# A change to a kernel

A Trainium2 kernel in Tile for eight cores. Each change is traced through the code before it is run; then its result is given, and at the end why.

## The inputs

From the reference program:

~~~python
D_MODEL = 1024
BATCH = 1
SEQ = 256
DEPTH = 1
CHUNK = 64
N_META = 16
META_PAD = CHUNK - N_META
D_MIX = D_MODEL
GLA_HEADS = 4
GLA_VAL = D_MIX // 2
GLA_DV = GLA_VAL // GLA_HEADS
GLA_KEY = GLA_VAL // 2
GLA_DK = GLA_KEY // GLA_HEADS
GLA_GATE_RANK = 16
GLA_TAU = 16.0
SSD_INNER = D_MIX - GLA_VAL
SSD_HEADDIM = 64
SSD_HEADS = SSD_INNER // SSD_HEADDIM
SSD_GROUPS = 2
SSD_HEADS_PER_GROUP = SSD_HEADS // SSD_GROUPS
SSD_STATE = 128
SSD_CONV = 4
SSD_CONV_CH = SSD_INNER + 2 * SSD_GROUPS * SSD_STATE
IN_SPLITS = (GLA_KEY, GLA_KEY, GLA_VAL, GLA_VAL, GLA_GATE_RANK, SSD_INNER, SSD_CONV_CH, SSD_HEADS)
D_IN_PROJ = sum(IN_SPLITS)
N_EXPERTS = 32
TOP_K = 4
D_FF = D_MODEL
SWIGLU_LIMIT = 7.0
SWIGLU_ALPHA = 1.702
MOE_BLOCK = 256
DEEPNORM_ALPHA = (2.0 * DEPTH) ** 0.25
DEEPNORM_BETA = (8.0 * DEPTH) ** -0.25
LN_EPS = 1e-5
RMS_EPS = 1e-6
kernel_name = "hymba_gla_ssd_deepnorm_moe"
~~~

The reference program's inputs, by name, type and shape, before any split over the cores:

~~~text
x: bfloat16 [1, 256, 1024]
meta_tokens: bfloat16 [16, 1024]
ln_in_g: bfloat16 [1024]
ln_in_b: bfloat16 [1024]
w_in: bfloat16 [1, 1024, 3096]
gla_w_a2: bfloat16 [1, 16, 256]
gla_b_a: bfloat16 [1, 256]
gla_norm_g: bfloat16 [1, 512]
ssd_conv_w: bfloat16 [1, 4, 1024]
ssd_conv_b: bfloat16 [1, 1024]
ssd_dt_bias: bfloat16 [1, 8]
ssd_a_log: bfloat16 [1, 8]
ssd_d: bfloat16 [1, 8]
ssd_norm_g: bfloat16 [1, 512]
w_out: bfloat16 [1, 1024, 1024]
ln1_g: bfloat16 [1, 1024]
ln1_b: bfloat16 [1, 1024]
router_w: bfloat16 [1, 1024, 32]
router_b: bfloat16 [1, 32]
moe_w_gate: bfloat16 [1, 32, 1024, 1024]
moe_w_up: bfloat16 [1, 32, 1024, 1024]
moe_b_gate: bfloat16 [1, 32, 1024]
moe_b_up: bfloat16 [1, 32, 1024]
moe_w_down: bfloat16 [1, 32, 1024, 1024]
moe_b_down: bfloat16 [1, 32, 1024]
ln2_g: bfloat16 [1, 1024]
ln2_b: bfloat16 [1, 1024]
~~~

## The kernel

This version passes the check below. Parts that the changes do not touch are left out, as marked.

~~~python
from concourse import mybir, bass
from concourse.kernels.custom_comms.mesh import tile_mesh_allgather_device, tile_mesh_alltoall_device
M8 = ("core_a", "core_b", "hbm")
M4 = ("core_a", "core_b")
CAP = 64
XC = 128
ALPHA = 2.0 ** 0.25
DEPTH = 4
PARTS = ((0, 512, 64), (512, 256, 32), (768, 256, 32))
def input_shard_spec():
    e = (None, M8, None, None)
    b = (None, M8, None)
    return {
        "moe_w_gate": e, "moe_w_up": e, "moe_w_down": e,
        "moe_b_gate": b, "moe_b_up": b, "moe_b_down": b,
        "gla_w_a2": (None, None, M4), "gla_b_a": (None, M4),
        "ssd_dt_bias": (None, M8), "ssd_a_log": (None, M8), "ssd_d": (None, M8),
    }
def kernel(tc, ins, outs):
    nc = tc.nc
    dt = mybir.dt
    bf, f32 = dt.bfloat16, dt.float32
    AF = mybir.ActivationFunctionType
    OP = mybir.AluOpType
    AX = mybir.AxisListType
    RG = [list(range(8))]
    out = outs[0]
    V, A, PE, G = nc.vector, nc.scalar, nc.tensor, nc.gpsimd
# ... lines 29 to 33 left out
    with contextlib.ExitStack() as es:
# ... lines 35 to 38 left out
        wu = cp.tile([128, 512], bf, name="wu")
        V.memset(wu[:], 0.0)
        eps = cp.tile([128, 2], f32, name="eps")
        V.memset(eps[:, 0:1], 1e-5)
        V.memset(eps[:, 1:2], 1e-6)
        def rstd(o, v, e):
            A.activation(out=o, in_=v, func=AF.Sqrt, bias=e)
            V.reciprocal(out=o, in_=o)
        idb = cp.tile([128, 128], bf, name="idb")
        V.memset(idb[:], 1.0)
        G.affine_select(out=idb[:], in_=idb[:], pattern=[[-1, 128]], compare_op=OP.is_equal, fill=0.0, base=0, channel_multiplier=1)
        onesb = cp.tile([128, 128], bf, name="onesb")
        V.memset(onesb[:], 1.0)
        T = m1.tile([128, 128], f32, name="T")
# ... lines 53 to 55 left out
        T0 = m1.tile([128, 128], f32, name="T0")
        G.affine_select(out=T0[:], in_=T[:], pattern=[[0, 128]], compare_op=OP.is_gt, fill=0.0, base=16, channel_multiplier=-1)
        IND = m1.tile([128, 2, 2], f32, name="IND")
# ... lines 59 to 62 left out
        Ls = cp.tile([128, 128], bf, name="Ls")
        G.affine_select(out=Ls[:], in_=onesb[:], pattern=[[1, 128]], compare_op=OP.is_gt, fill=0.0, base=0, channel_multiplier=-1)
        onesr = m1.tile([128, 272], bf, name="onesr")
        V.memset(onesr[:], 1.0)
        a1 = m1.tile([17, 272], bf, name="a1")
        V.memset(a1[:], 1.0)
        jk0 = cp.tile([128, 2], f32, name="jk0")
        A.activation(out=jk0[:], in_=eps[:], func=AF.Sqrt)
        jkv = cp.tile([128, 8], f32, name="jkv")
        V.memset(jkv[:, ds(pidv, 1)], 0.0)
        psA_cm = tc.psum_pool(name="psA", bufs=1)
        psA = psA_cm.__enter__()
        def ps(shape, d, tag, bufs):
            return psA.tile(shape, d, name=f"ps_{tag}", tag=tag, bufs=bufs)
        def warm(n):
            for _ in range(n):
                p = psA.tile([128, 512], f32, name="ps_warm", tag="ms", bufs=2)
                PE.matmul(out=p[:], lhsT=wu[:, 0:128], rhs=wu[:], start=True, stop=True)
        warm(14)
        x = ins["x"][0]
        grt = cp.tile([128, 1024], bf, name="grt")
        grx = m1.tile([128, 1024], bf, name="grx")
        P0 = cp.tile([16, 128], bf, name="P0")
        P1 = cp.tile([48, 128], bf, name="P1")
        V.memset(P1[:], 0.0)
        xm = m1.tile([16, 1024], bf, name="xm")
        xt = [m1.tile([128, 1024], bf, name=f"xt{t}") for t in range(2)]
# ... lines 90 to 96 left out
        W = m1.tile([128, 8, 658], bf, name="W")
        cA, cK, cQ, cB, cC = 0, 16, 274, 402, 530
        pa, pc = pid // 2, pid // 4
        def wl(col, n, src):
            nc.sync.dma_start(out=W[:, :, col:col + n], in_=win[:, :, src])
            if col >= cK + 64 and n > 1 and tiny:
                pre(tiny.pop(0))
        wt = {}
        stream, small = [], []
        def pre(oi):
            nc.sync.dma_start(out=oi[0], in_=oi[1])
        wl(cA, 16, slice(1536, 1552))
        def wdma(o, i, units=1):
            d = nc.sync.dma_start(out=o, in_=i)
            queued = 0
            for p, u in reversed(stream):
                if queued >= DEPTH - 1:
                    tc.add_manual_dep(d.ins, p.ins.name, mybir.DependencyInfo(mybir.DependencyClass.Sync, mybir.DependencyReason.DATA), reason="bound the queue")
                    break
                queued += u
            stream.append((d, units))
            if len(stream) > 2:
                for _ in range(units):
                    if small:
                        pre(small.pop(0))
        G4 = cp.tile([8, 64], bf, name="G4")
        Wo = cp.tile([128, 8, 128], bf, name="Wo")
        wo = ins["w_out"][0]
        rwf = cp.tile([128, 8, 32], bf, name="rwf")
        gb8 = cp.tile([128, 2, 8], bf, name="gb8")
        rws = cp.tile([128, 33], bf, name="rws")
        rbb = cp.tile([128, 32], bf, name="rbb")
        Bg = cp.tile([64, 128], bf, name="Bg")
        Bd = cp.tile([128, 1024], bf, name="Bd")
        for i, v in enumerate((ins["ln_in_g"], ins["ln_in_b"], ins["ln1_g"], ins["ln1_b"])):
            v = v[:] if len(v.shape) == 1 else v[0]
            small.append((G4[2 * i:2 * i + 1, :], v[ds(pid * 64, 64)].unsqueeze(0)))
            small.append((G4[2 * i + 1:2 * i + 2, :].rearrange("o (h c) -> o h c", h=2), v[512:1024].rearrange("(h q) -> h q", h=2)[:, ds(pid * 32, 32)].unsqueeze(0)))
        for u in range(2):
            for c0, _, w in PARTS:
                lo = c0 // 8
                small.append((Wo[64 * u:64 * u + 64, :, lo:lo + w], wo[512 * u:512 * u + 512, ds(pid * w + c0, w)].rearrange("(r p) c -> p r c", p=64)))
        gate0 = wp.tile([128, 8192], bf, name="wgate", tag="w")
        wdma(gate0[:, 0:2048].rearrange("p (k c) -> p k c", k=2), ins["moe_w_gate"][0, 0, 0:256, :].rearrange("(k p) c -> p k c", p=128), 2)
        for c0, _, w in PARTS:
            lo = c0 // 8
            small.append((rws[lo:lo + w, 0:32], ins["router_w"][0][ds(pid * w + c0, w), :]))
            small.append((rws[lo:lo + w, 32:33], ins["ln1_g"][0][ds(pid * w + c0, w)].unsqueeze(1)))
        small.append((rwf[:], ins["router_w"][0].rearrange("(p k) e -> p k e", k=8)))
        small.append((gb8[:, 0, :], ins["ln1_g"][0].rearrange("(p k) -> p k", k=8)))
        small.append((gb8[:, 1, :], ins["ln1_b"][0].rearrange("(p k) -> p k", k=8)))
        small.append((rbb[:], ins["router_b"][:, :].broadcast_to([128, 32])))
        g2r = cp.tile([2, 1024], bf, name="g2r")
        for i, n in enumerate(("ln2_g", "ln2_b")):
            small.append((g2r[i:i + 1, :], ins[n][:, :]))
        for i, n in enumerate(("moe_b_gate", "moe_b_up")):
            small.append((Bg[32 * i:32 * i + 32, :], ins[n][0].rearrange("e (f p) -> (e f) p", p=128)))
        small.append((Bd[0:4, :], ins["moe_b_down"][0]))
        wa = m1.tile([17, 64], bf, name="wa")
        sc = cp.tile([128, 3], bf, name="sc")
        tiny = [(wa[0:16, :], ins["gla_w_a2"][0]), (wa[16:17, :], ins["gla_b_a"][:, :])]
        for i, n in enumerate(("ssd_dt_bias", "ssd_a_log", "ssd_d")):
            tiny.append((sc[:, i:i + 1], ins[n][:, :].broadcast_to([128, 1])))
        wl(cK + 256, 1, ds(pid + 3088, 1))
        wl(cK, 64, ds(pa * 64 + 256, 64))
# ... lines 162 to 180 left out
        def wload(nm, e):
            first = (nm, e) == ("gate", 0)
            t_ = gate0 if first else wp.tile([128, 8192], bf, name=f"w{nm}", tag="w")
            tv = t_[:].rearrange("p (k c) -> p k c", k=8)
            v = ins[f"moe_w_{nm}"][0, e].rearrange("(k p) c -> p k c", p=128)
            n = (2, 1, 1 if nm == "gate" else 2, 4)[e]
            for k in range(2 if first else 0, 8, n):
                wdma(tv[:, k:k + n, :], v[:, k:k + n, :], n)
            wt[nm, e] = tv
        def dload(j, e0):
            c0, n, _ = PARTS[j]
            m = 1024 // n
            t_ = wp.tile([128, 8192], bf, name=f"wd{j}", tag="w")
            tv = t_[:].rearrange("p (e k c) -> p e k c", e=m, k=8)
            for e in range(m):
                v = ins["moe_w_down"][0, e0 + e].rearrange("(k p) c -> p k c", p=128)
                step = 4 if j < 2 else m
                for k in (0, 4, 6) if j == 2 and e == 3 else range(0, 8, step):
                    q = 2 if j == 2 and e == 3 and k else step
                    wdma(tv[:, e, k:k + q, :], v[:, k:k + q, c0:c0 + n], max(1, step // m))
                wt["down", j, e0 + e] = tv[:, e]
# ... lines 202 to 204 left out
        D8 = cp.tile([8, 8, 64], bf, name="D8")
# ... lines 206 to 209 left out
        PT0 = cp.tile([128, 16], f32, name="PT0")
        V.tensor_copy(PT0[:], pp[:])
        GI, BI = 0, 8
        CX, CBI, G1, B1, NG = 0, 12, 16, 24, 32
        hT = m1.tile([128, 8, 272], bf, name="hT")
        mvs = m1.tile([128, 3, 2], f32, name="mvs")
        rsv = m1.tile([128, 3], f32, name="rsv")
        xns = []
        tiles = [(xt[0], 128, 16), (xt[1], 128, 144), (xm, 16, 0)]
        jm = m1.tile([16, 1024], bf, name="xn2")
        ms1 = m1.tile([16, 2], f32, name="ms1")
        A.activation(out=jm[:], in_=xm[:], func=AF.Copy, scale=1.0 / 1024, accum_out=mvs[0:16, 2, 0:1])
        nm0 = m1.tile([16, 1], f32, name="nm0")
        A.mul(out=nm0[:], in_=mvs[0:16, 2, 0:1], mul=-1.0)
        A.activation(out=jm[:], in_=xm[:], func=AF.Square, bias=nm0[:], accum_out=ms1[:, 0:1])
        A.activation(out=rsv[0:16, 2:3], in_=ms1[:, 0:1], func=AF.Sqrt, bias=eps[0:16, 0:1], scale=1.0 / 1024)
        for i in range(2):
            st = m1.tile([128, 2, 6], f32, name=f"st{i}")
            for j in range(2):
                V.bn_stats(out=st[:, j, :], in_=xt[i][:, j * 512:(j + 1) * 512])
            V.bn_aggr(out=mvs[:, i, :], in_=st[:])
            A.activation(out=rsv[:, i:i + 1], in_=mvs[:, i, 1:2], func=AF.Sqrt, bias=eps[:, 0:1])
        trs = [ps([128, 2, 272], bf, "pj", 4) for _ in range(4)]
        for i, (xx, n, c0) in enumerate(tiles):
            V.reciprocal(out=rsv[0:n, i:i + 1], in_=rsv[0:n, i:i + 1])
            xn = jm if i == 2 else (grt, grx)[i]
            xns.append(xn)
            V.tensor_scalar(out=xn[:], in0=xx[:], scalar1=mvs[0:n, i, 0:1], scalar2=rsv[0:n, i:i + 1], op0=OP.subtract, op1=OP.mult)
            for k in range(8):
                PE.transpose(out=trs[k // 2][:, k % 2, c0:c0 + n], in_=xn[:, k * 128:(k + 1) * 128], identity=idb[0:n, 0:n])
            warm(2)
        for k in range(8):
            if (k // 2) % 2:
                x2_i = A.activation(out=hT[:, k, :], in_=trs[k // 2][:, k % 2, :], func=AF.Identity, bias=PT0[:, BI + k:BI + k + 1], scale=PT0[:, GI + k:GI + k + 1])
            else:
                V.tensor_scalar(out=hT[:, k, :], in0=trs[k // 2][:, k % 2, :], scalar1=PT0[:, GI + k:GI + k + 1], scalar2=PT0[:, BI + k:BI + k + 1], op0=OP.mult, op1=OP.add)
        def proj_cm(lo, m):
            p = ps([128, 272], f32, "pj", 4)
            for k in range(8):
                PE.matmul(out=p[0:m, :], lhsT=W[:, k, lo:lo + m], rhs=hT[:, k, :], start=(k == 0), stop=(k == 7))
            return p
        pa1 = proj_cm(cA, 16)
        V.tensor_copy(a1[0:16, :], pa1[0:16, :])
        pp1 = ps([128, 48], bf, "tr", 2)
        PE.transpose(out=pp1[:], in_=P1[:], identity=idb[0:48, 0:48])
        PT = cp.tile([128, 48], f32, name="PT")
        V.tensor_copy(PT[:], pp1[:])
        PTh = m1.tile([128, 16], f32, name="PTh")
        V.tensor_scalar(out=PTh[:], in0=PT[:, 0:16], scalar1=0.5, scalar2=None, op0=OP.mult)
        diag = m1.tile([128, 15, 128], bf, name="diag")
        for g in range(15):
            (V if g < 8 or g in (12, 13) else G).tensor_scalar(out=diag[:, g, :], in0=idb[:], scalar1=PTh[:, g:g + 1], scalar2=None, op0=OP.mult)
        win_c = [0, 16, 144]
        tm = []
        for t in range(3):
            p = ps([128, 257], f32, "pj", 4)
            for k in range(8):
                PE.matmul(out=p[:], lhsT=hT[:, k, win_c[t]:win_c[t] + 128], rhs=W[:, k, cK:cK + 257], start=(k == 0), stop=(k == 7))
            tm.append(p)
        pg = ps([128, 3, 64], f32, "ms", 2)
        for t in range(3):
            PE.matmul(out=pg[:, t, :], lhsT=a1[:, win_c[t]:win_c[t] + 128], rhs=wa[:], start=True, stop=True)
        SP_ = m1.tile([128, 3, 65], f32, name="SP_")
        kv = m1.tile([128, 3, 128], bf, name="kv")
        hx = m1.tile([128, 2, 128], f32, name="hx")
# ... lines 275 to 280 left out
        ea = m1.tile([128, 1], f32, name="ea")
        with tc.issue_after(sp_i.ins):
            A.activation(out=ea[:], in_=sc[:, 1:2], func=AF.Exp)
        V.tensor_scalar(out=ea[:], in0=ea[:], scalar1=-1.0, scalar2=None, op0=OP.mult)
        d128 = m1.tile([128, 3, 128], f32, name="d128")
        V.tensor_copy(d128[:], SP_[:, :, 64:65].broadcast_to([128, 3, 128]))
        psf = ps([128, 3, 65], f32, "ms", 2)
        for t in range(3):
            PE.matmul(out=psf[:, t, :], lhsT=(T if t else T0)[:], rhs=SP_[:, t, :], start=True, stop=True)
        ptot = ps([128, 12], f32, "ms", 2)
        for t in range(3):
            ind = IND[:, 0 if t else 1, :]
            PE.matmul(out=ptot[0:64, 2 * t:2 * t + 2], lhsT=SP_[:, t, 0:64], rhs=ind, start=True, stop=True)
            PE.matmul(out=ptot[:, 6 + 2 * t:8 + 2 * t], lhsT=d128[:, t, :], rhs=ind, start=True, stop=True)
        esf = m1.tile([128, 3, 65], f32, name="esf")
        A.activation(out=esf[:, :, 0:64], in_=psf[:, :, 0:64], func=AF.Exp, scale=-1.0 / 16)
        A.activation(out=esf[:, :, 64:65], in_=psf[:, :, 64:65], func=AF.Exp, scale=ea[:])
        etg = m1.tile([64, 6], f32, name="etg")
        A.activation(out=etg[:], in_=ptot[0:64, 0:6], func=AF.Exp, scale=-1.0 / 16)
        ets = m1.tile([128, 6], f32, name="ets")
        A.activation(out=ets[:], in_=ptot[:, 6:12], func=AF.Exp, scale=ea[:])
        kd = m1.tile([128, 3, 64], bf, name="kd")
        V.tensor_tensor(out=kd[:], in0=kv[:, :, 0:64], in1=esf[:, :, 0:64], op=OP.mult)
        wd_ = m1.tile([128, 3], f32, name="wd_")
        V.tensor_tensor(out=wd_[:], in0=SP_[:, :, 64], in1=esf[:, :, 64], op=OP.mult)
        iof = m1.tile([128, XC], f32, name="iof")
        G.iota(iof[:], pattern=[[1, XC]], base=1, channel_multiplier=0, allow_small_or_imprecise_dtypes=True)
        iot = cp.tile([128, XC], bf, name="iot")
        G.tensor_copy(iot[:], iof[:])
        idf = cp.tile([128, 128], f32, name="idf")
        G.tensor_copy(idf[:], idb[:])
        E4 = cp.tile([128, 4, CAP], bf, name="E4")
        G.memset(E4[:], 2.0)
        G.affine_select(out=E4[:], in_=E4[:], pattern=[[-1, 4], [0, CAP]], compare_op=OP.is_equal, fill=0.0, base=0, channel_multiplier=1)
        gm = m1.tile([8, 8, 64], bf, name="gm")
        G.tensor_tensor(out=gm[:], in0=D8[:], in1=G4[:].unsqueeze(1).broadcast_to([8, 8, 64]), op=OP.mult)
        ahs = cp.tile([128, 2, 128], f32, name="ahs")
# ... lines 318 to 324 left out
        qT = m1.tile([64, 272], bf, name="qT")
        for g, (lo, nm) in enumerate(((cQ, "x"), (cB, "b"), (cC, "c"))):
            p = proj_cm(lo, 128)
            up = m1.tile([128, 275], bf, name=f"up{nm}")
            V.memset(up[:, 0:3], 0.0)
            if g == 1:
                A.copy(out=up[:, 3:275], in_=p[:])
            else:
                V.tensor_copy(up[:, 3:275], p[:])
            if g == 0:
                V.tensor_scalar(out=qT[:], in0=up[0:64, 3:275], scalar1=0.125, scalar2=None, op0=OP.mult)
            ups.append(up)
        cvs = []
        for g in range(3):
# ... lines 339 to 342 left out
            th = m1.tile([128, 272], f32, name=f"th{g}", tag="th", bufs=2)
            A.activation(out=th[:], in_=p[:], func=AF.Tanh)
            cv = m1.tile([128, 272], bf, name=f"cv{g}")
            V.scalar_tensor_tensor(out=cv[:], in0=th[:], scalar=1.0, in1=p[:], op0=OP.add, op1=OP.mult)
            cvs.append(cv)
        thz = m1.tile([128, 2, 128], f32, name="thz")
        A.activation(out=thz[:], in_=hx[:], func=AF.Tanh)
        sl = m1.tile([128, 2, 128], f32, name="sl")
        V.scalar_tensor_tensor(out=sl[:], in0=thz[:], scalar=1.0, in1=hx[:], op0=OP.add, op1=OP.mult)
        pgs = ps([128, 512], f32, "ms", 2)
        PE.matmul(out=pgs[:], lhsT=onesb[0:8, :], rhs=gm[:].rearrange("p j c -> p (j c)"), start=True, stop=True)
        gsl = cp.tile([128, 4, 128], f32, name="gsl")
        A.mul(out=gsl[:].rearrange("p j c -> p (j c)"), in_=pgs[:], mul=ALPHA)
        with tc.issue_after(wos_i.ins):
            G.tensor_tensor(out=ahs[:], in0=ahs[:], in1=gsl[:, 0:1, :].broadcast_to([128, 2, 128]), op=OP.mult)
            G.tensor_tensor(out=ahs[:], in0=ahs[:], in1=gsl[:, 1:2, :].broadcast_to([128, 2, 128]), op=OP.add)
        grw = cp.tile([128, 32], f32, name="grw")
# ... lines 360 to 364 left out
        btm = m1.tile([128, 3, 128], bf, name="btm")
        A.copy(out=btm[:], in_=ptr[:, :, 0:128])
        xw = m1.tile([128, 3, 64], bf, name="xw")
        for t in range(3):
            V.tensor_scalar(out=xw[:, t, :], in0=ptr[:, t, 128:192], scalar1=wd_[:, t:t + 1], scalar2=None, op0=OP.mult)
        xsD = m1.tile([128, 2, 64], f32, name="xsD")
        V.tensor_scalar(out=xsD[:], in0=ptr[:, 1:3, 128:192], scalar1=sc[:, 2:3], scalar2=None, op0=OP.mult)
        UA = ps([128, 3, 128], f32, "pj", 4)
        UB = ps([128, 2, 128], f32, "pj", 4)
# ... lines 374 to 377 left out
        Ss = m1.tile([128, 5, 64], f32, name="Ss")
        Sg = m1.tile([64, 5, 64], f32, name="Sg")
        Ssb = m1.tile([128, 5, 64], bf, name="Ssb")
        Sgb = m1.tile([64, 5, 64], bf, name="Sgb")
        Y = ps([128, 2, 128], f32, "ms", 2)
        V.tensor_copy(Ss[:, 0, :], UA[:, 0, 0:64])
        V.tensor_copy(Sg[:, 0, :], UA[0:64, 0, 64:128])
        for c in range(1, 5):
            (t, r0, n, U, s) = chunks[c]
            ti = 2 * t + (1 if r0 else 0)
            V.scalar_tensor_tensor(out=Ss[:, c, :], in0=Ss[:, c - 1, :], scalar=ets[:, ti:ti + 1], in1=U[:, s, 0:64], op0=OP.mult, op1=OP.add)
            V.scalar_tensor_tensor(out=Sg[:, c, :], in0=Sg[:, c - 1, :], scalar=etg[:, ti:ti + 1], in1=U[0:64, s, 64:128], op0=OP.mult, op1=OP.add)
# ... lines 390 to 394 left out
        GB = cp.tile([128, 2, 32], f32, name="GB")
        y1 = m1.tile([128, 2, 64], f32, name="y1")
        V.tensor_tensor(out=y1[:], in0=Y[:, :, 64:128], in1=xsD[:], op=OP.add)
        V.tensor_tensor(out=y1[:], in0=y1[:], in1=sl[:, :, 64:128], op=OP.mult)
        mix = m1.tile([128, 2, 128], bf, name="mix")
        V.tensor_tensor(out=mix[:, :, 0:64], in0=Y[:, :, 0:64], in1=sl[:, :, 0:64], op=OP.mult)
        ss = m1.tile([128, 2, 2], f32, name="ss")
        jk = m1.tile([128, 64], f32, name="jk")
# ... lines 403 to 409 left out
        pay1 = m1.tile([128, 132], f32, name="pay1")
        pv_i = V.tensor_copy(pay1[:, 0:128].bitcast(bf), pm[:])
        pa_i = A.copy(out=pay1[:, 128:132], in_=ss[:].rearrange("p t w -> p (t w)"))
        A1 = cp.tile([128, 8, 132], f32, name="A1")
        tile_mesh_allgather_device(tc, A1[:], pay1[:], "R p f -> S p R f", replica_groups=RG)
        with tc.issue_after(pv_i.ins), tc.issue_after(pa_i.ins), tc.issue_after(pm_i.ins):
            jk2 = cp.tile([128, 4], f32, name="jk2")
# ... lines 417 to 425 left out
        rr = m2.tile([128, 2, 6], f32, name="rr")
        rv = rr[:].rearrange("p t h -> p h t")
        pr = ssA.rearrange("p (h u) (t w) -> p h u t w", u=2, w=2)
        V.tensor_tensor(out=rv[:, 0:4, :], in0=pr[:, :, 0, :, 0], in1=pr[:, :, 1, :, 0], op=OP.add)
        V.tensor_reduce(out=rv[:, 4:6, :], in_=ssA.rearrange("p (g u) (t w) -> p g t u w", u=4, w=2)[:, :, :, :, 1], axis=AX.X, op=OP.add)
        rstd(rr[:], rr[:], eps[:, 1:2])
        PSs = ps([128, 2, 2, 128], f32, "ms", 2)
        z1 = mp.tile([128, 2, 128], f32, name="z1")
        PGs = [ps([128, 4, 128], f32, "pj", 4) for _ in range(2)]
        for t in range(2):
            for r in range(8):
                h, u, g, v = r // 2, r % 2, r // 4, r % 4
                PE.matmul(out=PGs[t][:, h, :], lhsT=A1b[0:64, r, t * 128:(t + 1) * 128], rhs=Wos[0:64, r, :], start=(u == 0), stop=(u == 1))
                PSs_i = PE.matmul(out=PSs[:, t, g, :], lhsT=A1b[64:128, r, t * 128:(t + 1) * 128], rhs=Wos[64:128, r, :], start=(v == 0), stop=(v == 3))
        with tc.issue_after(PSs_i.ins):
            warm(4)
        def zs(t, h):
            return PGs[t][:, h, :] if h < 4 else PSs[:, t, h - 4, :]
        pay2 = m2.tile([128, 76], f32, name="pay2")
        zt = m2.tile([128, 4, 128], f32, name="zt")
# ... lines 446 to 449 left out
        zc = m2.tile([128, 2, 128], f32, name="zc")
        V.scalar_tensor_tensor(out=z1[:, 0, :], in0=zs(0, 0), scalar=rr[:, 0, 0:1], in1=ahs[:, 0, :], op0=OP.mult, op1=OP.add)
        V.tensor_scalar(out=zc[:, 0, :], in0=zs(0, 1), scalar1=rr[:, 0, 1:2], scalar2=None, op0=OP.mult)
        V.scalar_tensor_tensor(out=z1[:, 0, :], in0=zs(0, 2), scalar=rr[:, 0, 2:3], in1=z1[:, 0, :], op0=OP.mult, op1=OP.add)
        V.scalar_tensor_tensor(out=zc[:, 0, :], in0=zs(0, 3), scalar=rr[:, 0, 3:4], in1=zc[:, 0, :], op0=OP.mult, op1=OP.add)
        V.scalar_tensor_tensor(out=z1[:, 0, :], in0=zs(0, 4), scalar=rr[:, 0, 4:5], in1=z1[:, 0, :], op0=OP.mult, op1=OP.add)
        V.scalar_tensor_tensor(out=zc[:, 0, :], in0=zs(0, 5), scalar=rr[:, 0, 5:6], in1=zc[:, 0, :], op0=OP.mult, op1=OP.add)
        V.tensor_tensor(out=z1[:, 0, :], in0=z1[:, 0, :], in1=zc[:, 0, :], op=OP.add)
        V.scalar_tensor_tensor(out=z1[:, 1, :], in0=zs(1, 4), scalar=rr[:, 1, 4:5], in1=ahs[:, 1, :], op0=OP.mult, op1=OP.add)
        V.bn_stats(out=pay2[:, 0:6], in_=z1[:, 0, :])
        V.scalar_tensor_tensor(out=z1[:, 1, :], in0=zs(1, 5), scalar=rr[:, 1, 5:6], in1=z1[:, 1, :], op0=OP.mult, op1=OP.add)
        V.tensor_tensor(out=z1[:, 1, :], in0=z1[:, 1, :], in1=zt[:, 0, :], op=OP.add)
        V.bn_stats(out=pay2[:, 6:12], in_=z1[:, 1, :])
        pay2z = m2.tile([128, 128], f32, name="pay2z")
        pz_i = G.tensor_copy(pay2z[:].bitcast(bf), z1[:].rearrange("p t c -> p (t c)"))
        A2z = m2.tile([128, 8, 128], f32, name="A2z")
        tile_mesh_allgather_device(tc, A2z[:], pay2z[:], "R p f -> S p R f", replica_groups=RG, stream="z")
        z1T = m2.tile([128, 256], f32, name="z1T")
        pl = ps([128, 64], f32, "ms", 2)
# ... lines 469 to 472 left out
        for t in range(2):
            with tc.issue_after(pz1_i.ins):
                pl2_i = PE.matmul(out=pl[:, 32 * t:32 * t + 32], lhsT=z1T[:, t * 128:(t + 1) * 128], rhs=grw[:], start=True, stop=True)
        pl_i = V.tensor_copy(pay2[:, 12:76], pl[:])
        A2 = m2.tile([128, 8, 76], f32, name="A2")
        tile_mesh_allgather_device(tc, A2[:], pay2[:], "R p f -> S p R f", replica_groups=RG, stream="l")
        with tc.issue_after(pl_i.ins), tc.issue_after(pl2_i.ins), tc.issue_after(zT_i.ins), tc.issue_after(pz_i.ins):
            ptb = ps([128, 64], bf, "tr", 2)
            ptb_i = PE.transpose(out=ptb[:], in_=Bg[:], identity=idb[0:64, 0:64])
            BT = mp.tile([128, 64], f32, name="BT")
            bt_i = A.copy(out=BT[:], in_=ptb[:])
            with tc.issue_after(ptb_i.ins), tc.issue_after(bt_i.ins):
                g2 = cp.tile([128, 2, 1024], bf, name="g2")
# ... lines 486 to 490 left out
            grf = m2.tile([128, 8, 64], f32, name="grf")
# ... lines 492 to 495 left out
            grh_i = G.tensor_tensor(out=grh[:, 1], in0=grf, in1=grh[:, 0], op=OP.subtract)
            with tc.issue_after(g2_i.ins):
                pgb = ps([128, 64], f32, "tr", 2)
                for i in range(2):
# ... lines 500 to 504 left out
            fb = mp.tile([128, 2, 1024], bf, name="fb")
            with tc.issue_after(grh_i.ins):
                G.memset(fb[:], 0.0)
        A2b = A2z[:].bitcast(bf)
        mv1 = mp.tile([128, 2, 2], f32, name="mv1")
        for t in range(2):
            ag_i = V.bn_aggr(out=mv1[:, t, :], in_=A2[:, :, 6 * t:6 * t + 6])
        rs1 = mp.tile([128, 2], f32, name="rs1")
        rstd(rs1[:], mv1[:, :, 1], eps[:, 0:1])
        nm1 = m2.tile([128, 2], f32, name="nm1")
        with tc.issue_after(ag_i.ins):
            V.tensor_scalar(out=nm1[:], in0=mv1[:, :, 0], scalar1=-1.0, scalar2=None, op0=OP.mult)
        Lsum = m2.tile([128, 64], f32, name="Lsum")
        with tc.issue_after(ag_i.ins):
            V.tensor_reduce(out=Lsum[:], in_=A2[:, :, 12:76].rearrange("p r e -> p e r"), axis=AX.X, op=OP.add)
        nb1 = m2.tile([128, 2], f32, name="nb1")
        V.tensor_tensor(out=nb1[:], in0=nm1[:], in1=rs1[:], op=OP.mult)
        xh = mp.tile([128, 2, 1024], bf, name="xh")
        for t in range(2):
            A.activation(out=xh[:, t, 0:512].rearrange("p (r c) -> p r c", r=8), in_=A2b[:, :, t * 128:t * 128 + 64], func=AF.Identity, bias=nb1[:, t:t + 1], scale=rs1[:, t:t + 1])
            o_, i_ = xh[:, t, 512:1024].rearrange("p (h r c) -> p r h c", h=2, r=8), A2b[:, :, t * 128 + 64:t * 128 + 128].rearrange("p r (h c) -> p r h c", h=2)
            if t:
                G.tensor_scalar(out=o_, in0=i_, scalar1=rs1[:, t:t + 1], scalar2=nb1[:, t:t + 1], op0=OP.mult, op1=OP.add)
            else:
                A.activation(out=o_, in_=i_, func=AF.Identity, bias=nb1[:, t:t + 1], scale=rs1[:, t:t + 1])
        lg = mp.tile([128, 2, 32], f32, name="lg")
        mx = mp.tile([128, 2, 8], f32, name="mx")
        nmx = mp.tile([128, 2], f32, name="nmx")
        ex = mp.tile([128, 2, 32], f32, name="ex")
        em = mp.tile([128, 2, 32], f32, name="em")
        mk = mp.tile([128, 2, 32], f32, name="mk")
        sm = mp.tile([128, 2], f32, name="sm")
# ... lines 537 to 540 left out
        m4 = m2.tile([128, 2, 4], bf, name="m4")
# ... lines 542 to 549 left out
        pos = mp.tile([128, 2, 4], f32, name="pos")
        V.scalar_tensor_tensor(out=pos[:], in0=pps[:, 0:2, :], scalar=1.0, in1=m4[:], op0=OP.add, op1=OP.mult)
        S = mp.tile([128, 2, 4, CAP], bf, name="S")
        XT = mp.tile([128, 8, 4, CAP], bf, name="XT")
        for t in range(2):
            s_i = V.tensor_tensor(out=S[:, t], in0=iot[:, 0:CAP].unsqueeze(1).broadcast_to([128, 4, CAP]), in1=pos[:, t, :].unsqueeze(2).broadcast_to([128, 4, CAP]), op=OP.is_equal)
        cmx = m2.tile([128, 1], f32, name="cmx")
        V.tensor_reduce(out=cmx[:], in_=pps[:, 2, :], axis=AX.X, op=OP.max)
        cmi = mp.tile([128, 5], dt.int32, name="cmi")
        V.tensor_copy(cmi[:, 0:1], cmx[:])
        V.tensor_copy(cmi[:, 1:5], pps[:, 2, :])
        def evict(dst, src, D, on_act):
            if on_act:
                return A.activation(out=dst, in_=src, func=AF.Identity, bias=PT[:, B1 + D:B1 + D + 1], scale=PT[:, G1 + D:G1 + D + 1])
            return V.tensor_scalar(out=dst, in0=src, scalar1=PT[:, G1 + D:G1 + D + 1], scalar2=PT[:, B1 + D:B1 + D + 1], op0=OP.mult, op1=OP.add)
        for d in range(8):
            px = ps([128, 4 * CAP], f32, "pj", 4)
# ... lines 567 to 573 left out
        def swiglu(pool, shape, pg, pu, hid, e, f0):
            def bias(i):
                c = 32 * i + 8 * e + f0
                return BT[:, c:c + shape[1]].unsqueeze(2).broadcast_to(shape)
            av = pool.tile(shape, f32, name="av")
            V.scalar_tensor_tensor(out=av[:], in0=pg[:], scalar=1.0, in1=bias(0), op0=OP.mult, op1=OP.add)
            V.tensor_scalar(out=av[:], in0=av[:], scalar1=7.0, scalar2=None, op0=OP.min)
            th = pool.tile(shape, f32, name="th_")
            A.activation(out=th[:], in_=av[:], func=AF.Tanh, scale=0.851)
            uv = pool.tile(shape, f32, name="uv")
            V.scalar_tensor_tensor(out=uv[:], in0=pu[:], scalar=1.0, in1=bias(1), op0=OP.mult, op1=OP.add)
            V.tensor_scalar(out=uv[:], in0=uv[:], scalar1=7.0, scalar2=-7.0, op0=OP.min, op1=OP.max)
            V.scalar_tensor_tensor(out=uv[:], in0=uv[:], scalar=1.0, in1=av[:], op0=OP.add, op1=OP.mult)
            V.scalar_tensor_tensor(out=hid, in0=th[:], scalar=1.0, in1=uv[:], op0=OP.add, op1=OP.mult)
        def spill(fx, e, off):
            px2 = fx.tile([128, 2], f32, name="px2")
            V.tensor_scalar(out=px2[:], in0=pos[:, :, e], scalar1=float(off), scalar2=None, op0=OP.subtract)
            Sx = fx.tile([128, 2, XC], bf, name="Sx")
            SGx = fx.tile([128, 2, XC], bf, name="SGx")
            GTx = fx.tile([128, 2, 128], bf, name="GTx")
            ptx = psB.tile([128, 2, 128], bf, name="fptg", tag="py", bufs=2)
            for t in range(2):
                V.tensor_scalar(out=Sx[:, t, :], in0=iot[:], scalar1=px2[:, t:t + 1], scalar2=None, op0=OP.is_equal)
                V.tensor_scalar(out=SGx[:, t, :], in0=Sx[:, t, :], scalar1=g4[:, t, e:e + 1], scalar2=None, op0=OP.mult)
                PE.transpose(out=ptx[:, t, :], in_=SGx[:, t, :], identity=idb[:])
            V.tensor_copy(GTx[:], ptx[:])
            XTx = fx.tile([128, 8, XC], bf, name="XTx")
            for d in range(8):
                px = psB.tile([128, XC], f32, name="fpx", tag="py", bufs=2)
                for t in range(2):
                    PE.matmul(out=px[:], lhsT=xh[:, t, d * 128:(d + 1) * 128], rhs=Sx[:, t, :], start=(t == 0), stop=(t == 1))
                evict(XTx[:, d, :], px[:], d, d % 2 == 0)
            hx_ = fx.tile([128, 8, XC], bf, name="hidx")
            for h in range(2):
                pr = []
                for i, n in enumerate(("gate", "up")):
                    p = psB.tile([128, 4, XC], f32, name=f"fp{i}", tag=f"pgu{i}")
                    for q in range(2):
                        w_ = fx.tile([128, 8, 256], bf, name="fw", bufs=2)
                        G.dma_start(out=w_[:], in_=ins[f"moe_w_{n}"][0, e].rearrange("(k p) c -> p k c", p=128)[:, :, 512 * h + 256 * q:512 * h + 256 * q + 256])
                        for f in range(2):
                            for k in range(8):
                                PE.matmul(out=p[:, 2 * q + f, :], lhsT=w_[:, k, f * 128:(f + 1) * 128], rhs=XTx[:, k, :], start=(k == 0), stop=(k == 7))
                    pr.append(p)
                swiglu(fx, [128, 4, XC], pr[0], pr[1], hx_[:, 4 * h:4 * h + 4, :], e, 4 * h)
            for h in range(2):
                py = psB.tile([128, 512], f32, name="fpy", tag="pgu0")
                for q in range(2):
                    w_ = fx.tile([128, 4, 512], bf, name="fwd", tag="fw", bufs=2)
                    G.dma_start(out=w_[:], in_=ins["moe_w_down"][0, e].rearrange("(k p) c -> p k c", p=128)[:, 4 * q:4 * q + 4, 512 * h:512 * h + 512])
                    for f in range(4):
                        PE.matmul(out=py[:], lhsT=hx_[:, 4 * q + f, :], rhs=w_[:, f, :], start=(q == 0 and f == 0), stop=(q == 1 and f == 3))
                yb = fx.tile([128, 512], bf, name="fyb")
                V.tensor_copy(yb[:], py[:])
                for t in range(2):
                    pc_ = psB.tile([128, 512], f32, name="fpc", tag="py", bufs=2)
                    PE.matmul(out=pc_[:], lhsT=GTx[:, t, :], rhs=yb[:], start=True, stop=True)
                    fv = fb[:, t, 512 * h:512 * h + 512]
                    V.tensor_tensor(out=fv, in0=pc_[:], in1=fv, op=OP.add)
        ep = es.enter_context(tc.sbuf_pool(name="ep", bufs=1, reuse_waits="tile"))
        psB = es.enter_context(tc.psum_pool(name="psB", bufs=1, reuse_waits="tile"))
        acc = [[psB.tile([128, PARTS[j][1]], f32, name=f"acc{j}{t}") for t in range(2)] for j in range(2)]
        g4 = mp.tile([128, 2, 4], f32, name="g4")
        GT = mp.tile([128, 4, 2, 128], bf, name="GT")
        SG = mp.tile([128, 4, 2, 2, CAP], bf, name="SG")
        ah1 = mp.tile([128, 2, 128], f32, name="ah1")
        G4T = mp.tile([4, 2, 128], bf, name="G4T")
        g4b = mp.tile([128, 2, 4], bf, name="g4b")
        def gates():
            for t in range(2):
                with tc.issue_after(ev_i.ins):
                    V.tensor_scalar(out=nmx[:, t:t + 1], in0=mx[:, t, 0:1], scalar1=-1.0, scalar2=None, op0=OP.mult)
                with tc.issue_after(ev_i.ins):
                    V.tensor_scalar(out=mk[:, t, :], in0=lg[:, t, :], scalar1=mx[:, t, 3:4], scalar2=None, op0=OP.is_ge)
                with tc.issue_after(eva_i.ins):
                    A.activation(out=ex[:, t, :], in_=lg[:, t, :], func=AF.Exp, bias=nmx[:, t:t + 1])
            V.tensor_tensor(out=em[:], in0=mk[:], in1=ex[:], op=OP.mult)
            V.tensor_reduce(out=sm[:], in_=em[:], axis=AX.X, op=OP.add)
            V.reciprocal(out=sm[:], in_=sm[:])
            V.tensor_scalar(out=sm[:], in0=sm[:], scalar1=0.5, scalar2=None, op0=OP.mult)
            V.tensor_copy(g4[:], em[:, :, ds(pidv * 4, 4)])
            V.tensor_tensor(out=g4[:], in0=g4[:], in1=sm[:].unsqueeze(2).broadcast_to([128, 2, 4]), op=OP.mult)
            V.tensor_scalar(out=g4b[:], in0=g4[:], scalar1=2.0, scalar2=None, op0=OP.mult)
            ptf = psB.tile([4, 2, 128], bf, name="ptf", tag="py", bufs=2)
            for t in range(2):
                PE.transpose(out=ptf[:, t, :], in_=g4b[:, t, :], identity=idb[:])
            A.copy(out=G4T[:], in_=ptf[:])
            ptg = psB.tile([128, 8, 128], bf, name="ptg", tag="py", bufs=2)
            for e in range(4):
                for t in range(2):
                    V.tensor_scalar(out=SG[:, e, t], in0=S[:, t, e, :].unsqueeze(1).broadcast_to([128, 2, CAP]), scalar1=g4[:, t, e:e + 1], scalar2=None, op0=OP.mult)
                    PE.transpose(out=ptg[:, 2 * e + t, :], in_=SG[:, e, t].rearrange("p u c -> p (u c)"), identity=idb[:])
            A.copy(out=GT[:].rearrange("p e t c -> p (e t) c"), in_=ptg[:])
            for t in range(2):
                G.tensor_scalar(out=ah1[:, t, :], in0=z1[:, t, :], scalar1=mv1[:, t, 0:1], scalar2=rs1[:, t:t + 1], op0=OP.subtract, op1=OP.mult)
            G.tensor_tensor(out=ah1[:], in0=ah1[:], in1=gsl[:, 2:3, :].broadcast_to([128, 2, 128]), op=OP.mult)
            G.tensor_tensor(out=ah1[:], in0=ah1[:], in1=gsl[:, 3:4, :].broadcast_to([128, 2, 128]), op=OP.add)
        hids = [ep.tile([128, 8, CAP], bf, name=f"hid{e}") for e in range(4)]
        sw_cm = tc.sbuf_pool(name="sw", bufs=1, reuse_waits="tile")
        sw = sw_cm.__enter__()
        todo = [(0, 0), (0, 2), (1, 0), (2, 0)]
        for e in range(4):
            pr = []
            for i, n in enumerate(("gate", "up")):
                p = psB.tile([128, 8, CAP], f32, name=f"pgu{i}")
                for k in range(8):
                    for f in range(8):
                        PE.matmul(out=p[:, f, :], lhsT=wt[n, e][:, k, f * 128:(f + 1) * 128], rhs=XT[:, k, e, :], start=(k == 0 and f == 0), stop=(f == 7 and k == 7))
                pr.append(p)
                if e < 2:
                    dload(*todo.pop(0))
            swiglu(sw, [128, 8, CAP], pr[0], pr[1], hids[e][:], e, 0)
            if e == 0:
                gates()
        sw_cm.__exit__(None, None, None)
        def cs(j):
            return slice(PARTS[j][0], PARTS[j][0] + PARTS[j][1])
        def begin(j):
            for t in range(2):
                PE.matmul(out=acc[j][t][:], lhsT=G4T[:, t, :], rhs=Bd[0:4, cs(j)], start=True, stop=False)
        def spilled(j):
            for t in range(2):
                PE.matmul(out=acc[j][t][:], lhsT=idb[:], rhs=fb[:, t, cs(j)], start=False, stop=False)
        begin(0)
        begin(1)
        why = "a count of the 256 tokens"
        cmax = nc.values_load(cmi[0:1, 0:1], min_val=0, max_val=256, skip_runtime_bounds_check_because=why)
        with tc.If(cmax > CAP):
            for e in range(4):
                ce = nc.values_load(cmi[0:1, 1 + e:2 + e], min_val=0, max_val=256, skip_runtime_bounds_check_because=why)
                for off in (CAP, CAP + XC):
                    with tc.If(ce > off):
                        with tc.sbuf_pool(name="fx", bufs=1) as fx:
                            spill(fx, e, off)
            spilled(0)
            spilled(1)
        tp = es.enter_context(tc.sbuf_pool(name="tp", bufs=1, reuse_waits="tile"))
        z2 = tp.tile([128, 2, 128], f32, name="z2")
        ag, bn_i = [], []
        def down(j, e):
            w = wt["down", j, e]
            n = PARTS[j][1]
            yb = tp.tile([128, n], bf, name="yb", bufs=2)
            py = []
            for i in range(n // 256):
                own = (i, e % 2) if j == 0 else (e // 2, e % 2)
                if own[1]:
                    py.append(psB.tile([128, 256], f32, name="pyh", tag=f"pgu{own[0]}"))
                else:
                    py.append(psB.tile([128, 256], f32, name="pyh", tag="py", bufs=2))
            for f in range(4):
                for i in range(n // 256):
                    for u in range(2):
                        PE.matmul(out=py[i][64 * u:64 * u + 64, :], lhsT=hids[e][:, 2 * f + u, :], rhs=w[:, 2 * f + u, 256 * i:256 * i + 256], start=(f == 0), stop=(f == 3))
            for i in range(n // 256):
                if (i if j == 0 else e) % 2:
                    A.copy(out=yb[:, 256 * i:256 * i + 256], in_=py[i][:])
                else:
                    V.tensor_copy(yb[:, 256 * i:256 * i + 256], py[i][:])
            def combine():
                for t in range(2):
                    last = PE.matmul(out=acc[j][t][:], lhsT=GT[:, e, t, :], rhs=yb[:], start=False, stop=(e == 3))
                return last
            return combine
        def pack(j):
            w = PARTS[j][2]
            pay3 = tp.tile([128, 8, 2, w], bf, name=f"pay3{j}")
            V.tensor_copy(pay3[:, :, 0, :], acc[j][0][:].rearrange("p (r c) -> p r c", r=8))
            A.copy(out=pay3[:, :, 1, :], in_=acc[j][1][:].rearrange("p (r c) -> p r c", r=8))
            return pay3
        def exchange(j, pay3):
            w = PARTS[j][2]
            A3 = tp.tile([128, 8, 2 * w], bf, name=f"A3{j}")
            tile_mesh_alltoall_device(tc, A3[:], pay3[:].rearrange("p r t c -> p r (t c)"), replica_groups=RG, stream=(None, "l", "z")[j])
            return A3
        def residual(j, A3):
            w = PARTS[j][2]
            lo = PARTS[j][0] // 8
            pf = psB.tile([128, 2, w], f32, name="pf", tag=f"pgu{j % 2}")
            for r in range(8):
                pf_i = PE.matmul(out=pf[:].rearrange("p t c -> p (t c)"), lhsT=idb[:], rhs=A3[:, r, :], start=(r == 0), stop=(r == 7))
            zj = z2[:, :, lo:lo + w]
            V.tensor_tensor(out=zj, in0=pf[:], in1=ah1[:, :, lo:lo + w], op=OP.add)
            n = w + (12 if j == 2 else 0)
            pay = tp.tile([128, n], f32, name=f"pay4{j}")
            A.copy(out=pay[:, 0:w].bitcast(bf).rearrange("p (t c) -> p t c", t=2), in_=zj)
            if j == 2:
                for t in range(2):
                    bn_i.append(V.bn_stats(out=pay[:, w + 6 * t:w + 6 * t + 6], in_=z2[:, t, :]).ins)
            A4 = tp.tile([128, 8, n], f32, name=f"A4{j}")
            tile_mesh_allgather_device(tc, A4[:], pay[:], "R p f -> S p R f", replica_groups=RG, stream=(None, "r", "l")[j])
            ag.append(A4)
            return pf_i
        def downs(j, es_, c):
            for e in es_:
                n = down(j, e)
                if c:
                    c()
                c = n
            return c
        downs(0, range(4), None)()
        pay0 = pack(0)
        last_i = downs(1, range(4), None)()
        pay1 = pack(1)
        with tc.issue_after(last_i.ins):
            acc.append([psB.tile([128, 256], f32, name=f"acc2{t}", tag=f"acc0{t}") for t in range(2)])
            begin(2)
            spilled(2)
            last_i = downs(2, range(4), None)()
        hold = tp.tile([128, 1], bf, name="hold")
        h_i = G.tensor_copy(hold[:], wt["down", 2, 2][:, 7, 0:1])
        with tc.issue_after(h_i.ins):
            A30 = exchange(0, pay0)
            A31 = exchange(1, pay1)
            A3 = exchange(2, pack(2))
        jk3 = tp.tile([128, 2], f32, name="jk3")
        A.activation(out=jk3[:], in_=hids[3][:, 7, 0:2], func=AF.Sqrt, scale=0.0)
        with tc.issue_after(last_i.ins):
            pf_i = residual(0, A30)
            with tc.issue_after(pf_i.ins):
                pf_i = residual(1, A31)
        with tc.issue_after(pf_i.ins):
            p = psB.tile([128, 512], f32, name="pwm", tag="py", bufs=2)
            for _ in range(3):
                PE.matmul(out=p[:], lhsT=wu[:, 0:128], rhs=wu[:], start=True, stop=True)
        pf_i = residual(2, A3)
        pzo = []
        for h in range(2):
            p = psB.tile([128, 512], f32, name="pzo", tag=("py", "pgu1")[h], bufs=(2, 1)[h])
            with tc.issue_after(pf_i.ins):
                pf_i = PE.matmul(out=p[:], lhsT=idb[:], rhs=g2[:, 1, 512 * h:512 * h + 512], start=True, stop=False)
            pzo.append(p)
        with tc.issue_after(pf_i.ins):
            p = psB.tile([128, 512], f32, name="pwm", tag="py", bufs=2)
            for _ in range(10):
                PE.matmul(out=p[:], lhsT=wu[:, 0:128], rhs=wu[:], start=True, stop=True)
        def zin(j, t):
            w = PARTS[j][2]
            return ag[j][:, :, 0:w].bitcast(bf)[:, :, t * w:(t + 1) * w]
        def zv(x, j):
            return x[:, cs(j)].rearrange("p (r c) -> p r c", r=8)
        zg = tp.tile([128, 1024], bf, name="zg")
        mv4 = tp.tile([128, 2, 2], f32, name="mv4")
        rs4 = tp.tile([128, 2], f32, name="rs4")
        for t in range(2):
            V.bn_aggr(out=mv4[:, t, :], in_=ag[2][:, :, 32 + 6 * t:38 + 6 * t])
        rstd(rs4[:], mv4[:, :, 1], eps[:, 0:1])
        zc = tp.tile([128, 1024], bf, name="zc")
        for j in range(3):
            with tc.issue_after(bn_i[-1]):
                V.tensor_copy(zv(zc, j), zin(j, 0))
            V.tensor_tensor(out=zv(zg, j), in0=zin(j, 1), in1=zv(g2[:, 0], j), op=OP.mult)
        dg = tp.tile([128, 2, 128], bf, name="dg")
        dg_i = V.tensor_scalar(out=dg[:, 0, :], in0=idb[:], scalar1=rs4[:, 1:2], scalar2=None, op0=OP.mult)
        nb4 = tp.tile([128, 1], f32, name="nb4")
        with tc.issue_after(dg_i.ins):
            V.scalar_tensor_tensor(out=nb4[:], in0=mv4[:, 1, 0:1], scalar=-1.0, in1=rs4[:, 1:2], op0=OP.mult, op1=OP.mult)
        A.mul(out=dg[:, 1, :], in_=idb[:], mul=nb4[:])
        zo = tp.tile([128, 2, 1024], bf, name="zo")
        for h in range(2):
            c_ = slice(512 * h, 512 * h + 512)
            last_i = PE.matmul(out=pzo[h][:], lhsT=dg[:, 0, :], rhs=zg[:, c_], start=False, stop=False)
        for h in range(2):
            c_ = slice(512 * h, 512 * h + 512)
            with tc.issue_after(last_i.ins):
                PE.matmul(out=pzo[h][:], lhsT=dg[:, 1, :], rhs=g2[:, 0, c_], start=False, stop=True)
            A.copy(out=zo[:, 1, c_], in_=pzo[h][:])
            nc.scalar.dma_start(out=out[0, 128:256, c_], in_=zo[:, 1, c_])
        st_i = None
        for h in range(2):
            c_ = slice(512 * h, 512 * h + 512)
            zf = zo[:, 0, c_]
            with tc.issue_after(st_i) if st_i else contextlib.nullcontext():
                V.tensor_scalar(out=zf, in0=zc[:, c_], scalar1=mv4[:, 0, 0:1], scalar2=rs4[:, 0:1], op0=OP.subtract, op1=OP.mult)
            V.tensor_tensor(out=zf, in0=zf, in1=g2[:, 0, c_], op=OP.mult)
            st_i = V.tensor_tensor(out=zf, in0=zf, in1=g2[:, 1, c_], op=OP.add).ins
            nc.sync.dma_start(out=out[0, 0:128, c_], in_=zf)
~~~

## The check

Each version is built for the chip and then run in the instruction-level simulator with its race detector on. The run must end, and the outputs must be finite and agree with the reference within bounds. A version can fail by a data race, a semaphore race, a deadlock, NaN or inf, wrong values, a read of memory that it has not written, or a refusal by the build. The simulator fills memory that was never written with NaN and refuses most reads of bytes that still belong to an earlier tile. Tile gives a tile its slot at its first write; tiles of one tag take their slots in the order in which the code first writes them, while other ready work may be reordered; a deadlock over slots is found when the kernel is built.

## Change 1, to the kernel above

~~~diff
--- before.py
+++ after.py
@@ -754,14 +754,14 @@
                 pf_i = PE.matmul(out=pf[:].rearrange("p t c -> p (t c)"), lhsT=idb[:], rhs=A3[:, r, :], start=(r == 0), stop=(r == 7))
             zj = z2[:, :, lo:lo + w]
             V.tensor_tensor(out=zj, in0=pf[:], in1=ah1[:, :, lo:lo + w], op=OP.add)
-            n = w + (12 if j == 2 else 0)
+            n = w + (12 if j else 0)
             pay = tp.tile([128, n], f32, name=f"pay4{j}")
             A.copy(out=pay[:, 0:w].bitcast(bf).rearrange("p (t c) -> p t c", t=2), in_=zj)
-            if j == 2:
+            if j:
                 for t in range(2):
-                    bn_i.append(V.bn_stats(out=pay[:, w + 6 * t:w + 6 * t + 6], in_=z2[:, t, :]).ins)
-            A4 = tp.tile([128, 8, n], f32, name=f"A4{j}")
-            tile_mesh_allgather_device(tc, A4[:], pay[:], "R p f -> S p R f", replica_groups=RG, stream=(None, "r", "l")[j])
+                    bn_i.append(V.bn_stats(out=pay[:, w + 6 * t:w + 6 * t + 6], in_=z2[:, t, (0, 0, lo)[j]:lo + w]).ins)
+            A4 = tp.tile([128, 16 if j == 2 else 8, n], f32, name=f"A4{j}")
+            tile_mesh_allgather_device(tc, A4[:, 0:8, :], pay[:], "R p f -> S p R f", replica_groups=RG, stream="rst"[j])
             ag.append(A4)
             return pf_i
         def downs(j, es_, c):
@@ -809,16 +809,18 @@
                 PE.matmul(out=p[:], lhsT=wu[:, 0:128], rhs=wu[:], start=True, stop=True)
         def zin(j, t):
             w = PARTS[j][2]
-            return ag[j][:, :, 0:w].bitcast(bf)[:, :, t * w:(t + 1) * w]
+            return ag[j][:, 0:8, 0:w].bitcast(bf)[:, :, t * w:(t + 1) * w]
         def zv(x, j):
             return x[:, cs(j)].rearrange("p (r c) -> p r c", r=8)
         zg = tp.tile([128, 1024], bf, name="zg")
         mv4 = tp.tile([128, 2, 2], f32, name="mv4")
         rs4 = tp.tile([128, 2], f32, name="rs4")
-        for t in range(2):
+        for t in (1, 0):
             V.bn_aggr(out=mv4[:, t, :], in_=ag[2][:, :, 32 + 6 * t:38 + 6 * t])
-        rstd(rs4[:], mv4[:, :, 1], eps[:, 0:1])
+            rstd(rs4[:, t:t + 1], mv4[:, t, 1:2], eps[:, 0:1])
         zc = tp.tile([128, 1024], bf, name="zc")
+        with tc.issue_after(bn_i[-1]):
+            V.tensor_copy(ag[2][:, 8:16, 32:44], ag[1][:, :, 32:44])
         for j in range(3):
             with tc.issue_after(bn_i[-1]):
                 V.tensor_copy(zv(zc, j), zin(j, 0))
~~~

### Trace

1. The hunks, in order.
   - `residual`, payload width: `n = w + (12 if j else 0)` widens `pay41` from 32 to 44 f32 columns. `pay40` stays 64 and `pay42` stays 44.
   - `residual`, statistics: `if j:` adds two `V.bn_stats` at j = 1. The input becomes `z2[:, t, (0, 0, lo)[j]:lo + w]`, and `bn_i` grows from 2 to 4 entries.
   - `residual`, gather: `A42` gets shape [128, 16, 44], and the gather targets `A4[:, 0:8, :]`. Streams become "r", "s", "t" in place of None, "r", "l".
   - `zin`: reads `ag[j][:, 0:8, 0:w]`.
   - Tail statistics: the loop runs `for t in (1, 0)`, and `rstd` moves inside it on one-column slices.
   - New `V.tensor_copy(ag[2][:, 8:16, 32:44], ag[1][:, :, 32:44])`, placed after `zc = tp.tile(...)`.

2. The statistics ranges, by hand. `PARTS` gives w = 64, 32, 32 and lo = 0, 64, 96.
   - j = 0: no statistics are taken.
   - j = 1: the range is `z2[:, t, 0:96]`. Columns 0:64 are written by the `V.tensor_tensor(out=zj, ...)` of `residual(0, A30)` and columns 64:96 by that of `residual(1, A31)`. Both precede the read in the code.
   - j = 2: the range is `z2[:, t, 96:128]`, written by the `zj` just before it.
   Together the two calls cover all 128 local columns once. The output `pay[:, 32 + 6t:38 + 6t]` gives 32:38 and 38:44, inside n = 44. The operands are SBUF f32 on VectorE. These ranges hold.

3. Are `pay41` columns all written before the gather reads them? `A.copy(out=pay[:, 0:w].bitcast(bf)...)` covers 0:32, since 2·32 bf16 values are 32 f32 words. The two `bn_stats` cover 32:44. The gather reads 0:44, and every byte has a writer that comes earlier in the code.

4. The gathers. `A41` is [128, 8, 44] and is filled whole from `pay41`. `A42[:, 0:8, :]` is eight ranks of 44 columns, which matches `pay42`. Rows 0:8 are the leading part of the free dimension, so the partition stays dim 0. Rows 8:16 of `A42` receive nothing from the gather: 8·44 of the 16·44 words per partition are written. The stream names "s" and "t" are new in the printed code; the collective's own body is not printed, so its semaphores per stream cannot be traced.

5. `zin`. For j = 2 the slice is `ag[2][:, 0:8, 0:32].bitcast(bf)`, giving 64 bf16 columns; t = 0 takes 0:32 and t = 1 takes 32:64. For j = 0 it is 128 bf16 columns, split at 64. The slice `0:8` keeps the eight-rank shape that `zv` needs. This is right in all three trips.

6. Tail, first trip, t = 1: `V.bn_aggr(out=mv4[:, t, :], in_=ag[2][:, :, 32 + 6 * t:38 + 6 * t])`. The middle index is a full `:`. `ag[2]` is now 16 rows, so the operand is `A42[:, 0:16, 38:44]`, 16 records of 6. The second trip, t = 0, reads `A42[:, 0:16, 32:38]`. Who wrote rows 8:16 by then?

7. The candidates for that write are few. `tile_mesh_allgather_device(tc, A4[:, 0:8, :], ...)` writes rows 0:8 only. The other writer is `V.tensor_copy(ag[2][:, 8:16, 32:44], ag[1][:, :, 32:44])`. In the changed text it stands below the whole `for t in (1, 0)` loop and below `zc = tp.tile([128, 1024], bf, name="zc")`. No other printed line names rows 8:16 of `A42`, and `A4` is a fresh `tp` tile under its own name `A42`.

8. Could scheduling still put the copy ahead of the aggregations? Dependencies are recorded as the instructions are traced. At the trace of `bn_aggr`, rows 8:16 have no writer, so no read-after-write edge exists. When the copy is traced it writes bytes that both `bn_aggr` instructions read, so a write-after-read edge places it after them. `with tc.issue_after(bn_i[-1]):` adds only an edge from the j = 2, t = 1 `bn_stats` to the copy, which does not lift it above `bn_aggr`. All three run on VectorE, whose queue the Trainium skill's TensorE page describes as strict FIFO, so the queue offers no reversal either. On every schedule both aggregations read rows 8:16 before the copy.

9. What do those bytes hold? `A42` spans 16·44·4 = 2816 bytes per partition. The second half of it, in columns 32:44, has never been written under this tile. Either the bytes were never written at all and hold the simulator's NaN fill, or they lie where tiles of closed pools stood, such as `sw` or the earlier work pools, and still belong to those. The exact address cannot be formed because several pool lines are left out. Both cases are reads of memory this tile has not written. If only the fill were carried on, `mv4`, `rs4`, `dg` and both halves of `out` would become NaN, but the read comes first.

10. The remaining places, briefly. Splitting `rstd` into `rs4[:, t:t + 1]` with `mv4[:, t, 1:2]` keeps shapes [128, 1], and both columns are written before `dg` and the last `tensor_scalar` use them. The copy's shapes match: [128, 8, 12] on both sides, from columns that step 3 showed written on every rank. Records with unequal spans (96 and 32 columns) would enter one aggregation; whether `bn_aggr` weights them by a count is something the Trainium skill does not say, and step 8 is met earlier.

11. Space. `A41` grows by 8·12·4 = 384 bytes, `pay41` by 48 and `A42` by 1408, which is 1840 bytes per partition. Growth is small and the total cannot be formed from the printed lines.

12. Weighing. The certain fault is the order in the tail: both `bn_aggr` read `ag[2][:, 8:16, ...]` ahead of the only line that fills it, on every schedule and every core. The new stream names are only unseen, not shown to be wrong. The forecast is a read of bytes not yet written in `A42`, with NaN in the outputs as the second form the same fault could take.

Verdict before the run: it reads memory that it has not written, or goes out of bounds (chance of passing: 3 in 100).

### Result

The version read memory that it had not written, or went out of bounds.

~~~text
concourse.bass_interp.WorkerFailure: Worker process crashed during simulation: 2 (exit code 1), 3 (exit code 1), 4 (exit code 1)
Worker 2 raised RuntimeError: Attempt to read data for sbuf tensor A42_4032 (id: 395) accessed memory that's potentially conflicting with
- cv0_553 (line 345, id: 79)
- th1_561 (line 343, id: 80)
- cv1_563 (line 345, id: 81)
~~~

## Trying a fix

Steps 6 to 9 found this fault. Worker 2's refused read is in A42_4032; the bytes still belong to cv0_553, th1_561 and cv1_563, so step 9's earlier-tile case occurred. The copy that fills rows 8:16 must precede both aggregations, which need all 16 records.

~~~diff
--- before.py
+++ after.py
@@ -816,10 +816,10 @@
         mv4 = tp.tile([128, 2, 2], f32, name="mv4")
         rs4 = tp.tile([128, 2], f32, name="rs4")
+        with tc.issue_after(bn_i[-1]):
+            V.tensor_copy(ag[2][:, 8:16, 32:44], ag[1][:, :, 32:44])
         for t in (1, 0):
             V.bn_aggr(out=mv4[:, t, :], in_=ag[2][:, :, 32 + 6 * t:38 + 6 * t])
             rstd(rs4[:, t:t + 1], mv4[:, t, 1:2], eps[:, 0:1])
         zc = tp.tile([128, 1024], bf, name="zc")
-        with tc.issue_after(bn_i[-1]):
-            V.tensor_copy(ag[2][:, 8:16, 32:44], ag[1][:, :, 32:44])
         for j in range(3):
             with tc.issue_after(bn_i[-1]):
~~~

The moved copy writes 8·12 columns per partition, exactly the second half of what the two aggregations read, and both now depend on it and on the gather. No space is added. The remaining risks are the unequal records of 96 and 32 columns, which need weighting by count, and the streams "s" and "t", which the crash could have hidden. Both look smaller than the fault removed, so a pass is likely. Chance of passing: 87 in 100.

The patched version passed the check.

The run confirms that with the copy ahead of both `bn_aggr`, all 16 records are read after they are written, and that the outputs, with records of 96 and 32 columns, agree with the reference within bounds in the simulator; the patched version was not run on a chip. The patch cures the fault and keeps the split statistics, the streams and the one-column `rstd`. It gives up running the aggregations ahead of the copy, an order that was never valid. The printed lines show no other place to mend.

## Why change 1 failed

The rule is that a read waits only for writers already traced; a writer traced later is made to wait for that read instead. It comes from the check's refusal of bytes that still belong to an earlier tile, and from the order in which dependencies are recorded. Before the change the gather, traced first, filled all 8 rows that the bare `:` took in. A chip would be harmed: it would aggregate leftover bytes into `mv4` and `rs4`, giving wrong values.

The trace in hindsight. The forecast was right. Steps 6 to 8 decided it and hold. The message settles the doubt left open in step 9: the bytes belonged to earlier tiles and were not the fill. The patched version keeps `stream="rst"[j]`, so the unseen streams of step 4 did no harm in the simulator. It also keeps the unequal records, and these did no harm in the simulator either. That the outputs are within bounds does not by itself show how `bn_aggr` weights the records, which step 10 left open. Steps 9 and 11 rested partly on left-out pool lines, and step 4 on the unprinted collective body.

To carry over. When a change enlarges a gathered tile and fills the added rows by a separate copy, check that the copy stands in the code before each read whose bare `:` now takes in those rows; a read is made to wait only for writers already traced.
